# A change to a kernel

A Trainium2 kernel in raw Bass. Each change is traced through the code before it is run; then its result is given, and at the end why.

## The inputs

From the reference program:

~~~python
D_MODEL = 1024
BATCH = 1
SEQ = 256
DEPTH = 1
PLE_DIM = 256
HEAD_DIM = 64
FOX_HEADS = 8
RWKV_HEADS = 8
FOX_WIDTH = FOX_HEADS * HEAD_DIM
RWKV_WIDTH = RWKV_HEADS * HEAD_DIM
MIX_WIDTH = FOX_WIDTH + RWKV_WIDTH
Q_BLOCK = 128
DECAY_LORA = 64
ICLR_LORA = 64
GATE_LORA = 128
FOX_IN = 4 * FOX_WIDTH + FOX_HEADS
RWKV_IN = 3 * RWKV_WIDTH + DECAY_LORA + ICLR_LORA + GATE_LORA
IN_WIDTH = FOX_IN + RWKV_IN
FOX_SPLIT_IDX = (FOX_WIDTH, 2 * FOX_WIDTH, 3 * FOX_WIDTH, 4 * FOX_WIDTH)
RWKV_SPLIT_IDX = (RWKV_WIDTH, 2 * RWKV_WIDTH, 3 * RWKV_WIDTH,
                  3 * RWKV_WIDTH + DECAY_LORA, 3 * RWKV_WIDTH + DECAY_LORA + ICLR_LORA)
N_EXPERTS = 32
TOP_K = 4
EXPERT_FF = 1024
SWIGLU_LIMIT = 7.0
SWIGLU_ALPHA = 1.702
MOE_BLOCK = 256
NORM_EPS = 1e-6
GN_EPS = 64e-5
kernel_name = "fox_rwkv7_hybrid_moe_ple_block"
~~~

The reference program's inputs, by name, type and shape:

~~~text
x: float32 [1, 256, 1024]
p: float32 [1, 1, 256, 256]
mix_norm: float32 [1, 1024]
w_in: float32 [1, 1024, 3848]
fox_f_bias: float32 [1, 8]
fox_q_norm: float32 [1, 64]
fox_k_norm: float32 [1, 64]
rwkv_mu: float32 [1, 1792]
rwkv_w0: float32 [1, 512]
rwkv_w2: float32 [1, 64, 512]
rwkv_a0: float32 [1, 512]
rwkv_a2: float32 [1, 64, 512]
rwkv_g2: float32 [1, 128, 512]
rwkv_k_k: float32 [1, 512]
rwkv_k_a: float32 [1, 512]
rwkv_r_k: float32 [1, 8, 64]
rwkv_ln_w: float32 [1, 512]
rwkv_ln_b: float32 [1, 512]
w_out: float32 [1, 1024, 1024]
moe_norm: float32 [1, 1024]
w_router: float32 [1, 1024, 32]
b_router: float32 [1, 32]
w_gu: float32 [1, 32, 1024, 2048]
b_gu: float32 [1, 32, 2048]
w_down: float32 [1, 32, 1024, 1024]
b_down: float32 [1, 32, 1024]
ple_norm: float32 [1, 1024]
w_ple_gate: float32 [1, 1024, 1024]
w_ple_proj: float32 [1, 256, 1024]
final_norm: float32 [1024]
~~~

## The kernel

This version passes the check below. Parts that the changes do not touch are left out, as marked.

~~~python
from contextlib import ExitStack
import concourse.bass as bass
from concourse import mybir
F32 = mybir.dt.float32
F16 = mybir.dt.float16
I32 = mybir.dt.int32
ALU = mybir.AluOpType
ACT = mybir.ActivationFunctionType
AX = mybir.AxisListType
P = 128
D = 1024
SEQ = 256
TB = SEQ // P
KD = D // P
# ... lines 15 to 20 left out
NE = 32
TOPK = 4
# ... lines 23 to 29 left out
SLOTS = 64
NCH = SEQ // SLOTS
NITEM = NE + SEQ * TOPK // SLOTS
IW = NITEM + 1
NSLOT = 6
PW = 512
FAR = 1000.0
PLACE = (8, 9, 0, 1, 2, 10, 3, 6, 11, 7, 4, 5, 12, 13, 14)
NEXTRA = 3
PAD = -3.0e38
FOXW, RW0 = NHEAD * HD, 4 * NHEAD * HD + NHEAD
ZP = [(RW0 + 3 * FOXW, 256), (RW0 + FOXW, PW), (RW0, PW), (RW0 + 2 * FOXW, PW),
      (0, PW), (FOXW, PW), (3 * FOXW, PW), (2 * FOXW, PW)]
Z_PIECE = [0] * 2 + [1] * 4 + [2] * 4 + [3] * 4 + [4] * 4 + [5] * 4 + [6] * 4
NZ = len(Z_PIECE)
# ... lines 45 to 52 left out
CONST, NCONST = layout([("ident", P), ("blk", P), ("inclT", CH), ("strictT", CH), ("m0", CH)]
                       + [(f"m{k}T", CH) for k in range(6)]
                       + [("eye", CH), ("causal", 3 * P), ("reset", SEQ), ("tri", P), ("ones", SEQ),
                          ("iota_s", 2 * SLOTS), ("delta", NHEAD), ("iota_i", IW), ("thr", 1), ("eval", P),
# ... lines 57 to 77 left out
PE_STEPS += ["mean", "var", "xo00", "xo01", "T00", "xo10", "T01", "xo11", "T10", "lg0", "T11", "lg1", "pp0", "rank", "pp2",
             "rrT", "grT", "count", "pos", "ri", "gi", "ei"]
# ... lines 80 to 93 left out
    elif kind in ("t", "tt"):
# ... lines 95 to 107 left out
    elif kind in ("x", "y"):
        mixa += [f"{kind}{n}"]
DVE_STEPS = (["init", "hn0", "hn1"] + [f"hT{k}" for k in range(0, KD, 2)]
             + [f"sh{n}" for n in range(6)] + ["ksq", "scan"] + [f"sh{n}" for n in range(6, 10)] + ["kmax", "kk", "bprod"]
             + [f"sh{n}" for n in range(10, 14)] + ["tildes"]
             + mixv + ["wr", "cent", "vsq", "mix", "xo00", "xo01", "half0", "T00", "xo10", "half1", "T01", "xo11",
                       "sel0", "sel1", "rt", "top", "gr", "rr", "rrT", "valid", "oh", "tabs"])
# ... lines 115 to 118 left out
def fox_rwkv7_moe_ple(nc, t, out):
    with ExitStack() as ctx:
        def sb(name, shape, dt=F32):
            return ctx.enter_context(nc.sbuf_tensor(name, shape, dt))
        def sem(name):
            return ctx.enter_context(nc.semaphore(name))
        PS = ctx.enter_context(nc.psum_tensor("PS", [P, 8, 512], F32))
        PSF = PS[:, :, :].rearrange("p b n -> p (b n)")
        ring = sb("ring", [P, NSLOT, KD * PW])
        con = sb("con", [P, NCONST])
        prm = sb("prm", [P, NPARAM])
        xq = sb("xq", [P, TB * D])
        hT = sb("hT", [P, KD, SEQ])
        B = sb("B", [P, 15, D])
# ... lines 133 to 140 left out
        S = sb("S", [P, 2, NJ * HD])
        XU = sb("XU", [P, 2, NJ * HD])
        WC = sb("WC", [P, NJ * NC])
        col = sb("col", [P, 32])
        epsc = sb("epsc", [P, 4])
        EI = sb("EI", [1, 64], I32)
        RI = sb("RI", [P, IW, TB])
        GI = sb("GI", [P, IW, TB])
        bT = FG[:, :, :].rearrange("p a b -> p (a b)")[0:2 * NE, :]
        def c_(name):
            return con[:, CONST[name][0]:CONST[name][1]]
# ... lines 152 to 161 left out
            return PS[:, b, 0:w]
        def banks16(b):
            return PSF[:, b * 512:b * 512 + 1024].rearrange("p (g c) -> p g c", g=16)
        def two(b):
            return PSF[:, b * 512:b * 512 + 1024]
        xs = xq[:, :].rearrange("p (b d) -> p b d", b=TB)
        QT = xq[:, 0:D].rearrange("p (j t) -> p j t", j=NJ)
        KT = xq[:, D:2 * D].rearrange("p (j t) -> p j t", j=NJ)
        hn = B[:, PLACE[0]:PLACE[0] + 2, :]
        AR = B[:, PLACE[10]:PLACE[10] + 2, :].rearrange("p a n -> p (a n)").rearrange("p (g s c) -> p g s c", g=16, s=2)
        rzf = rz[:, :, :].rearrange("p a b -> p (a b)")[:, 0:1024]
        att = rz[:, :, :].rearrange("p a b -> p (a b)")[:, 0:768].rearrange("p (s n) -> p s n", s=2)
        lzf = LZ[:, :, :].rearrange("p a b -> p (a b)")[:, 0:384]
        mixT = hT
# ... lines 176 to 184 stand in the diff
        ht2 = hT[:, :, :].rearrange("p a b -> p (a b)")
        bdn = con[:, CONST["blk"][0]:CONST["blk"][0] + D]
        e_g, e_s, e_l, e_act = (ht2[:, 512 * a:512 * a + 512] for a in range(4))
        fv2 = FV[:, :, :].rearrange("p a b -> p (a b)")
        xT, aT = fv2[:, 0:512], fv2[:, 512:1024]
        PM = rzf[:, 0:TB * SLOTS].rearrange("p (b t) -> p b t", b=TB)
        PG = rzf[:, 128:128 + 2 * TB * SLOTS].rearrange("p (b t) -> p b t", b=TB)
        GTs = rzf[:, 512:768]
        OHB = rzf[0:2 * NE, 768:768 + SLOTS]
        ysb = B[:, 14, 0:512]
        Xg = B[:, 14, 512:1024]
        LG = S[:, 1, 0:72].rearrange("p (b e) -> p b e", b=TB)
        LGR = S[:, 1, 72:144].rearrange("p (b e) -> p b e", b=TB)
        TOP = S[:, 1, 144:160].rearrange("p (b n) -> p b n", b=TB)
        CQ, CK, CKh = lora[:, 0:SEQ], lora[:, SEQ:2 * SEQ], lora[:, 2 * SEQ:3 * SEQ]
        tmp8 = rzf[0:8, 0:768].rearrange("p (s t) -> p s t", s=3)
        R = S[:, 0, :].rearrange("p (s e) -> p s e", e=NE)
        RR = aT.rearrange("p (s e) -> p s e", e=NE)
        RRT, GRT = lora[:, 0:SEQ], lora[:, SEQ:2 * SEQ]
        SEL4 = lora[:, 2 * SEQ:3 * SEQ].rearrange("p (b n) -> p b n", b=TB)
        OH = lora[:, 768:768 + IW]
        EF = lora[:, 848:848 + IW]
        s_x = [sem(f"x{b}_landed") for b in range(TB)]
        s_in = sem("constants_landed")
        s_aux = sem("small_weights_landed")
        s_slot = [sem(f"slot{i}_landed") for i in range(NSLOT)]
# ... lines 211 to 217 stand in the diff
        s_gf = sem("final_gain_landed")
        s_pe = sem("tensor_steps_done")
        s_dve = sem("vector_steps_done")
        s_act = sem("scalar_steps_done")
        s_vl = sem("vector_op_done")
        s_al = sem("scalar_op_done")
        s_used = sem("expert_pieces_used")
        s_sel = sem("selection_built")
        s_ohb = sem("expert_one_hot_built")
        s_gath = sem("tokens_gathered")
        s_xg = sem("gathered_tokens_in_sbuf")
        s_xtp = sem("gathered_tokens_transposed")
        s_xT = sem("transposed_tokens_in_sbuf")
        s_gtp = sem("gate_matrix_transposed")
        s_gt = sem("gate_matrix_in_sbuf")
        s_glu = sem("glu_clamped")
        s_sig = sem("glu_sigmoid_done")
        s_eact = sem("expert_activation_done")
        s_atp = sem("activation_transposed")
        s_aT = sem("transposed_activation_in_sbuf")
        s_ysb = sem("expert_output_in_sbuf")
        s_scat = sem("expert_output_added")
        s_tpe = sem("tail_tensor_steps_done")
        s_tdve = sem("tail_vector_steps_done")
        s_tact = sem("tail_scalar_steps_done")
        s_out = sem("output_stored")
# ... lines 244 to 263 left out
        @block.sync
        def _(sp):
            for b in range(TB):
                sp.dma_start(xs[:, b, :], t["x"][:, b * D:(b + 1) * D]).then_inc(s_x[b], 16)
            sp.dma_start(con[:, :], t["con"]).then_inc(s_in, 16)
            sp.dma_start(prm[:, :], t["prm"]).then_inc(s_in, 16)
            def piece(n, src, cols):
                sp.dma_start(ring[:, n % NSLOT, 0:KD * cols], src).then_inc(s_slot[n % NSLOT], 16)
            for n in range(NSLOT):
                piece(n, t[f"wz{n}"], ZP[n][1])
                if n == 0:
                    sp.dma_start(lora[:, :], t["lora"]).then_inc(s_aux, 16)
                    sp.dma_start(wff[:, :, :], t["wff"].rearrange("p (k n) -> p k n", k=KD)).then_inc(s_aux, 16)
# ... lines 277 to 283 stand in the diff
            piece(6, t["wz6"], PW)
            after(5)
            piece(7, t["wz7"], PW)
            after(9)
            first_item(2)
            after(13)
            first_item(3)
            after(17)
            sp.dma_start(ring[:, 4, :], t["wo"][0]).then_inc(s_slot[4], 16)
            after(21)
            sp.dma_start(ring[:, 5, :], t["wo"][1]).then_inc(s_slot[5], 16)
            after(25)
            first_item(0)
            after(NZ + 2)
            first_item(1)
            sp.wait_ge(s_pe, pe_at[f"sc{NHEAD - 1}"])
# ... lines 300 to 344 stand in the diff
            sp.wait_ge(s_tact, tact_at["out10"])
            store(1, 0)
            sp.wait_ge(s_tdve, tdve_at["out11"])
            store(1, 1)
            sp.wait_ge(s_tact, tact_at["out01"])
            store(0, 1)
            sp.wait_ge(s_tdve, tdve_at["out00"])
            store(0, 0)
            sp.wait_ge(s_out, 16 * 4)
        @block.tensor
        def _(pe):
            def fin(mm, name):
                finish(mm, "pe", name)
            ident = c_("ident")
            blk = c_("blk")
# ... lines 360 to 368 left out
            def z(n, halves=(0, 1)):
# ... lines 370 to 376 left out
                first = n >= NZ or n == 0 or Z_PIECE[n - 1] != piece
                if first and n != NZ:
                    pe.wait_ge(s_slot[piece % NSLOT], 16 * (piece // NSLOT + 1))
# ... lines 380 to 382 left out
                w = ring[:, piece % NSLOT, 0:KD * width].rearrange("p (k c) -> p k c", k=KD)
# ... lines 384 to 419 left out
            def per_head(b0, lhs, rhs, n=CH):
                for g in range(16):
                    for h2 in range(2):
                        rows = slice(64 * h2, 64 * h2 + 64)
                        f = PSF[rows, b0 * 512 + g * n:b0 * 512 + (g + 1) * n]
                        mm = pe.matmul(f, lhs(rows, g), rhs(rows, g), start=True, stop=True)
# ... lines 426 to 499 left out
            def state(kind, c):
                def both(b0, pairs):
                    for j in range(NJ):
                        g = j * NC + c
                        for i, (lhs, rhs) in enumerate(pairs):
                            for h2 in range(2):
                                rows = slice(64 * h2, 64 * h2 + 64)
                                mm = pe.matmul(PS[rows, b0, j * 64:(j + 1) * 64], lhs(rows, g, j), rhs(rows, g, j),
                                               start=(i == 0), stop=(i == len(pairs) - 1))
# ... lines 509 to 545 left out
            def w_out(b, q, ks):
                w = ring[:, 4 + q, :].rearrange("p (k c) -> p k c", k=KD)
# ... lines 548 to 555 left out
            pe.wait_ge(s_slot[4], 32)
# ... lines 557 to 559 left out
            pe.wait_ge(s_slot[5], 32)
# ... lines 561 to 593 left out
            def project_late(b):
                for k in range(2):
                    mm = pe.matmul(bank(6 + b), pTt[:, k, b * P:(b + 1) * P], wproj1[k], start=(k == 0), stop=(k == 1))
# ... lines 597 to 599 left out
            pe.matmul(PS[:, 4, 0:NE], c_("tri"), R[:, 2, :], start=True, stop=True)
            pe.matmul(PS[:, 4, NE:2 * NE], c_("ones")[:, 0:P], R[:, 2, :], start=True, stop=False)
# ... lines 602 to 605 left out
            fin(pe.matmul(PS[:, 4, NE:2 * NE], c_("tri"), R[:, 3, :], start=False, stop=True), "rank")
# ... lines 607 to 609 left out
            def overflow_rows():
# ... lines 611 to 617 left out
                fin(mm, "grT")
                for b in range(TB):
                    mm = pe.matmul(PS[:, 5, 0:1], SEL4[:, b, :], c_("ones")[:, 0:1], start=(b == 0), stop=(b == 1))
                fin(mm, "count")
            def overflow_places():
                pe.wait_ge(s_dve, dve_at["valid"])
                fin(pe.matmul(PS[:, 0, 0:1], c_("tri"), col[:, 20:21], start=True, stop=True), "pos")
            def overflow_tables():
                pe.wait_ge(s_dve, dve_at["oh"])
                pe.wait_ge(s_act, act_at["grT"])
                for b in range(TB):
                    mm = pe.matmul(PS[:, 4, b * 64:b * 64 + IW], RRT[:, b * P:(b + 1) * P], OH, start=True, stop=True)
                fin(mm, "ri")
                for b in range(TB):
# ... lines 632 to 638 stand in the diff
                    for q in range(2):
                        rows = slice(NE * (2 * q + b), NE * (2 * q + b) + NE)
                        pe.matmul(bank(2 * q + b), GRT[rows, b * P:(b + 1) * P], bdn[rows, q * 512:(q + 1) * 512],
                                  start=True, stop=True)
            def gather(n):
                pe.wait_ge(s_sel, n)
                for b in range(TB):
                    for h in range(2):
                        mm = pe.matmul(PS[64 * h:64 * h + 64, 6, :], PM[:, b, :], xs[:, b, 512 * h:512 * h + 512],
                                       start=(b == 0), stop=(b == TB - 1))
                mm.then_inc(s_gath, 1)
            def turn(n):
                pe.wait_ge(s_xg, n)
                for c in range(4):
                    mm = pe.transpose(PS[:, 6, c * P:(c + 1) * P], Xg[:, c * P:(c + 1) * P], ident)
                mm.then_inc(s_xtp, 1)
            def scatter():
                for b in range(TB):
                    for q in range(2):
                        rows = slice(64 * q, 64 * q + 64)
                        mm = pe.matmul(bank(2 * q + b), GTs[rows, b * P:(b + 1) * P], ysb[rows, :],
                                       start=False, stop=False, skip_group_check=True)
                mm.then_inc(s_scat, 1)
            def scatter_last():
                for b in range(TB):
                    for q in range(2):
                        rows = slice(64 * q, 64 * q + 64)
# ... lines 666 to 681 stand in the diff
                                       start=(first and k == 0), stop=(q % 2 == 1 and k == 3))
                mm.then_inc(s_used, 1)
# ... lines 684 to 690 stand in the diff
                    for s in range(2):
                        pe.matmul(PS[64 * h:64 * h + 64, 6 + s, :], OHB[NE * s:NE * s + NE, :],
                                  bT[NE * s:NE * s + NE, 512 * h:512 * h + 512], start=True, stop=False)
                def former():
                    pe.wait_ge(s_ysb, i)
                    pe.wait_ge(s_gt, i)
                    scatter()
                def gate_matrix():
                    pe.wait_ge(s_glu, i + 1)
                    for b in range(TB):
                        mm = pe.transpose(PS[:, 5, b * P:(b + 1) * P], PG[:, b, :], ident)
                    mm.then_inc(s_gtp, 1)
                for q in range(4):
# ... lines 704 to 710 stand in the diff
                    former()
                if not last:
                    gate_matrix()
                if last:
                    pe.wait_ge(s_ple1, 32)
                    project_late(0)
                pe.wait_ge(s_eact, i + 1)
                for c in range(4):
                    mm = pe.transpose(PS[:, 7, c * P:(c + 1) * P], e_act[:, c * P:(c + 1) * P], ident)
                mm.then_inc(s_atp, 1)
# ... lines 721 to 742 stand in the diff
            project_late(1)
            def last_transposes(b, q):
                pe.wait_ge(s_tdve, tdve_at[f"x3{b}{q}"])
                for k in range(4):
                    a = (4 * q + k) * P
                    mm = pe.transpose(PS[:, 4 + q, k * P:(k + 1) * P], xs[:, b, a:a + P], ident)
                finish(mm, "tpe", f"t{b}{q}")
            def gates(b, q, ks, c0=0, c1=PW):
                w = wgate[:, q, :].rearrange("p (k c) -> p k c", k=KD)
                for k in ks:
                    mm = pe.matmul(PS[:, 2 * q + b if c0 == 0 else 4, 0:c1 - c0], hT[:, k, b * P:(b + 1) * P], w[:, k, c0:c1],
                                   start=(k == 0), stop=(k == KD - 1))
                return mm
            last_transposes(0, 0)
# ... lines 757 to 772 left out
        def _(act):
            chain = [0]
            def link(ins):
                chain[0] += 1
                ins.then_inc(s_al, 1)
                act.wait_ge(s_al, chain[0])
            def fin(ins, name):
                finish(ins, "act", name)
# ... lines 781 to 784 left out
            def inverse_root(dst, ss, bias):
                link(act.activation(dst, ss, ACT.Ln, bias=bias, scale=1.0 / D))
# ... lines 787 to 832 left out
            link(act.activation(flat(7), flat(7), ACT.Ln, scale=2.0 ** 30))
# ... lines 834 to 839 left out
            fin(act.activation(flat(5), two(4), ACT.Copy), "g")
# ... lines 841 to 844 left out
            fin(act.activation(flat(3), two(4), ACT.Copy), "vp")
            def rsqrt(dst, src, eps_col):
                link(act.activation(dst, src, ACT.Ln, bias=eps_col, scale=1.0 / HD))
                return act.activation(dst, dst, ACT.Exp, scale=-0.5)
            for kind, n in MIX_ORDER:
# ... lines 850 to 859 left out
                elif kind in ("bp", "kp"):
                    i, b0 = {"bp": (6, 6), "kp": (7, 4)}[kind]
                    pe_done(f"{kind}0")
                    fin(act.activation(flat(i), two(b0), ACT.Copy), kind)
                elif kind == "qss":
                    pe_done("qss0")
                    fin(rsqrt(rzf, two(0), eps), "qrs")
                elif kind == "kss":
                    pe_done("kss0")
                    fin(rsqrt(rzf, two(2), eps), "krs")
                elif kind == "q":
                    pe_done(f"q{n}")
                    fin(act.activation(flat(4), two(4), ACT.Copy), f"q{n}")
# ... lines 873 to 892 left out
            fin(rsqrt(flat(1), two(6), epsc[:, 1:2]), "gsd")
# ... lines 894 to 918 left out
            def projected(b):
                pe_done(f"pp{2 * b}")
                fin(act.activation(PP[:, b, 0:PW], bank(2 + b), ACT.Copy), f"pp{2 * b}")
# ... lines 922 to 931 left out
            def item(i, last=False):
                act.wait_ge(s_glu, i + 1)
                act.activation(e_s, e_g, ACT.Sigmoid, scale=SALPHA).then_inc(s_sig, 1)
                act.wait_ge(s_atp, i + 1)
                act.activation(aT, bank(7), ACT.Copy).then_inc(s_aT, 1)
                if not last:
                    gathered(i + 2)
                act.wait_ge(s_used, 6 * i + 6)
                act.activation(ysb, bank(4), ACT.Copy).then_inc(s_ysb, 1)
            item(0)
            act.wait_ge(s_dve, dve_at["tabs"])
            last_item = act.value_load(EI[0:1, NITEM + 1:NITEM + 2], min_val=NE - 1, max_val=NITEM - 1)
            with act.Fori(1, last_item) as i:
                item(i)
            item(last_item, last=True)
            def fin_t(ins, name):
                finish(ins, "tact", name)
            def square(name, n, src, at):
                fin_t(act.activation(junk[:, at:at + src.shape[-1]], src, ACT.Square, accum_out=col[:, n:n + 1]), name)
            def transposed(b):
# ... lines 952 to 956 left out
                for q in range(2):
                    act.wait_ge(s_tdve, tdve_at[f"x3{b}{q}"])
                    square(f"sq{b}{q}", 2 * b + q, xs[:, b, q * PW:(q + 1) * PW], PW * (2 * b + q))
            def root(name, dst, ss, bias):
                fin_t(act.activation(dst, ss, ACT.Ln, bias=bias, scale=1.0 / D), f"ln{name}")
                act.wait_ge(s_tact, tact_at[f"ln{name}"])
                fin_t(act.activation(dst, dst, ACT.Exp, scale=-0.5), f"rstd{name}")
            def gated(g, b, c0, c1, bank_, at):
                act.wait_ge(s_tpe, tpe_at[f"gate{g}"])
                fin_t(act.activation(gate[:, b * D + c0:b * D + c1], PS[:, bank_, at:at + c1 - c0],
                                     ACT.Sigmoid, scale=col[:, 4 + b:5 + b]), f"gate{g}")
            def squared(g, b, c0, c1):
                act.wait_ge(s_tdve, tdve_at[f"x4{g}"])
                square(f"sq{g}", 20 + g, xs[:, b, c0:c1], 4 * PW + (PW * g if g < 3 else 3 * PW))
# ... lines 971 to 992 left out
            fin_t(act.activation(col[:, 14:15], col[:, 21:22], ACT.Ln, bias=col[:, 18:19], scale=1.0 / D), "lnA")
            act.wait_ge(s_tdve, tdve_at["sq4"])
            fin_t(act.activation(col[:, 15:16], col[:, 24:25], ACT.Ln, bias=col[:, 19:20], scale=1.0 / D), "lnB")
# ... lines 996 to 999 left out
            fin_t(act.activation(xs[:, 1, 0:PW], xs[:, 1, 0:PW], ACT.Copy, scale=col[:, 15:16]), "out10")
            fin_t(act.activation(xs[:, 0, PW:D], xs[:, 0, PW:D], ACT.Copy, scale=col[:, 14:15]), "out01")
        @block.vector
        def _(v):
            chain = [0]
            def link(ins):
                chain[0] += 1
                ins.then_inc(s_vl, 1)
                v.wait_ge(s_vl, chain[0])
            def fin(ins, name):
                finish(ins, "dve", name)
                v.wait_ge(s_dve, dve_at[name])
# ... lines 1012 to 1017 left out
            def bc(name, g=16):
                return c_(name).unsqueeze(1).to_broadcast([P, g, CH])
# ... lines 1020 to 1032 left out
            def shift(n):
                dst = LZ[:, n, :] if n < 2 else b4((1, 0, 2)[(n - 2) // 4])[:, (n - 2) % 4, :]
                act_done(f"z{n}")
                link(tt(dst, rz[:, n % 4, 0:SEQ], rz[:, n % 4, 1:SEQ + 1], ALU.subtract))
                fin(v.scalar_tensor_tensor(out=dst, in0=dst, scalar=p_("mu", n), in1=rz[:, n % 4, 1:SEQ + 1],
                                           op0=ALU.mult, op1=ALU.add), f"sh{n}")
# ... lines 1039 to 1042 left out
            link(ins)
            fin(tt(flat(7), flat(6), flat(6), ALU.mult), "ksq")
            act_done("swaa")
            for j in range(NJ):
                ins = v.tensor_tensor_scan(b4(8)[:, j, :], c_("reset"), b4(3)[:, j, :], 0.0, ALU.mult, ALU.add)
            link(ins)
# ... lines 1049 to 1052 left out
            fin(v.tensor_scalar(flat(7), two(6), 1e-24, None, ALU.max), "kmax")
            act_done("nk")
            fin(tt(flat(6), flat(6), flat(7), ALU.mult), "kk")
            for j in range(NJ):
                ins = v.tensor_scalar(b4(10)[:, j, :], b4(4)[:, j, :], -1.0, p_("k_a", j), ALU.add, ALU.mult)
            link(ins)
            link(v.scalar_tensor_tensor(out=flat(1), in0=flat(10), scalar=1.0, in1=flat(1),
                                        op0=ALU.add, op1=ALU.mult))
            for j in range(NJ):
                ins = v.scalar_tensor_tensor(out=b4(7)[:, j, :], in0=b4(0)[:, j, :], scalar=p_("r_k", j),
# ... lines 1063 to 1072 left out
            link(tt(flat(4), flat(4), flat(6), ALU.mult))
            link(tt(flat(4), flat(4), flat(8), ALU.mult))
            pe_done("bn")
            fin(tt(flat(0), two(6), flat(2), ALU.mult), "tildes")
            def blocks4():
                return PSF[:, 2048:4096].rearrange("p (g s c) -> p g s c", g=16, s=2)
            def normalise(off, name, scale, step):
                link(tt(xq[:, off:off + D], xq[:, off:off + D], rzf, ALU.mult))
                fin(v.tensor_scalar(xq[:, off:off + D], xq[:, off:off + D], p_(name), scale, ALU.mult, ALU.mult), step)
# ... lines 1082 to 1091 left out
            for kind, n in MIX_ORDER:
                if kind == "z" and n == NZ:
                    link(v.memset(lora[:, 0:2 * SEQ], 0.0))
# ... lines 1095 to 1098 left out
                    link(v.tensor_scalar(tmp8[:, 1, :], tmp8[:, 0, :], -1.0, None, ALU.mult))
                    link(tt(tmp8[:, 1, :], tmp8[:, 0, :], tmp8[:, 1, :], ALU.max))
                    fin(v.tensor_scalar(tmp8[:, 2, :], tmp8[:, 0, :], 0.0, None, ALU.min), "ffabs")
                elif kind == "z" and n == NZ - 3:
                    act_done(f"z{n}")
                    fin(tt(rzf, xq[:, 0:D], xq[:, 0:D], ALU.mult), "qsq")
                elif kind == "z" and n == NZ + 1:
                    act_done("ffl")
                    link(tt(tmp8[:, 0, :], tmp8[:, 2, :], tmp8[:, 1, :], ALU.subtract))
                    link(v.tensor_tensor_scan(CQ[0:8, :], c_("ones")[0:8, :], tmp8[:, 0, :], 0.0, ALU.mult, ALU.add))
# ... lines 1109 to 1113 left out
                elif kind == "qss":
                    act_done("qrs")
                    normalise(0, "qn", HD ** -0.5, "qn")
                    fin(tt(rzf, xq[:, D:2 * D], xq[:, D:2 * D], ALU.mult), "ksqf")
                elif kind == "kss":
                    act_done("krs")
                    normalise(D, "kn", 1.0, "kn")
# ... lines 1121 to 1128 left out
                elif kind == "aa":
                    pe_done("aa0")
                    tt(b16(8), banks16(4), bc("m0"), ALU.mult)
                    link(tt(b16(14), b16(9), bc("m0T"), ALU.mult))
                    tt(b16(8), b16(8), bc("eye"), ALU.add)
                    fin(tt(b16(14), b16(14), bc("eye"), ALU.add), "aa")
# ... lines 1135 to 1137 left out
                elif kind == "t":
                    pe_done(f"t{n}")
                    fin(tt(flat(8), two(6), flat(8), ALU.add), f"t{n}")
                elif kind == "tt":
                    pe_done(f"tt{n}")
                    fin(tt(flat(14), two(4), flat(14), ALU.add), f"tt{n}")
                elif kind == "sc":
# ... lines 1145 to 1148 left out
                    link(tt(a, PS[:, n % 2, 0:3 * P], c_("causal"), ALU.add))
                    v.tensor_reduce(col[:, m:m + 1], a[:, 0:P], AX.X, ALU.max)
                    link(v.tensor_reduce(col[:, m + 1:m + 2], a[:, P:3 * P], AX.X, ALU.max))
# ... lines 1152 to 1154 left out
                elif kind == "pt":
                    act_done(f"p{n}")
                    a, u = att[:, n % 2, :], 26 + 2 * (n % 2)
                    link(v.reciprocal(col[:, u:u + 2], col[:, u:u + 2]))
                    v.tensor_scalar(a[:, 0:P], a[:, 0:P], col[:, u:u + 1], None, ALU.mult)
                    fin(v.tensor_scalar(a[:, P:3 * P], a[:, P:3 * P], col[:, u + 1:u + 2], None, ALU.mult), f"pr{n}")
                elif kind == "o" and n % 2:
# ... lines 1162 to 1164 left out
                    fin(v.scalar_tensor_tensor(out=mixT[:, j, :], in0=FG[:, j, :], scalar=1.0, in1=PS[:, 3, 0:SEQ],
                                               op0=ALU.add, op1=ALU.mult), f"o{n}")
# ... lines 1167 to 1169 left out
                elif kind == "d":
# ... lines 1171 to 1173 left out
                    link(tt(S[:, (n + 1) % 2, :], PS[:, 7, 0:256], S[:, n % 2, :], ALU.add))
# ... lines 1175 to 1182 left out
            fin(v.scalar_tensor_tensor(out=flat(8), in0=two(4), scalar=-1.0 / HD, in1=flat(8),
                                       op0=ALU.mult, op1=ALU.add), "cent")
            fin(tt(flat(1), flat(8), flat(8), ALU.mult), "vsq")
            act_done("gsd")
            link(tt(flat(8), flat(8), flat(1), ALU.mult))
            for j in range(NJ):
                ins = v.tensor_scalar(b4(8)[:, j, :], b4(8)[:, j, :], p_("ln_w", j), p_("ln_b", j), ALU.mult, ALU.add)
            link(ins)
            link(tt(flat(8), flat(8), flat(0), ALU.add))
            fin(tt(mixT[:, NJ:2 * NJ, :], b4(8), b4(5), ALU.mult), "mix")
            v.wait_ge(s_x2, 16)
            def add_mix(b, q):
                pe_done(f"xo{b}{q}")
                dst = xs[:, b, q * 512:(q + 1) * 512]
                fin(tt(dst, bank(2 * q + b), dst, ALU.add), f"xo{b}{q}")
# ... lines 1198 to 1201 left out
            def half_mean(b):
                act_done(f"sq{b}0")
                fin(v.tensor_scalar(col[:, 6 + b:7 + b], col[:, 2 * b:2 * b + 1], 1.0 / D, EPS, ALU.mult, ALU.add), f"half{b}")
            SEL, EX, RT = R[:, 2:4, :], R[:, 4:6, :], R[:, 6:8, :]
            def choose(b):
                act_done(f"rx{b}")
                pe_done(f"lg{b}")
                link(v.scalar_tensor_tensor(out=LG[:, b, 0:NE], in0=PS[:, b, 0:NE], scalar=col[:, 4 + b:5 + b], in1=brt[:, :],
                                            op0=ALU.mult, op1=ALU.add))
                link(v.max(TOP[:, b, :], LG[:, b, 0:NE]))
                link(v.memset(TOP[:, b, TOPK:8], PAD))
                link(v.match_replace(LGR[:, b, :], TOP[:, b, :], LG[:, b, :], PAD))
# ... lines 1214 to 1224 left out
            def tab(T, i, b):
                return T[:, i, b:b + 1] if isinstance(i, int) else T[:, bass.ds(i, 1), b]
            def select(i):
                for b in range(TB):
                    ins = v.tensor_scalar(PM[:, b, :], c_("iota_s")[:, 0:SLOTS], tab(RI, i, b), col[:, 4 + b:5 + b],
                                          ALU.is_equal, ALU.mult)
                ins.then_inc(s_sel, 1)
            def one_hot(i):
                e = float(i) if isinstance(i, int) else EF[0:2 * NE, bass.ds(i, 1)]
                v.tensor_scalar(OHB, c_("eval")[0:2 * NE, 0:SLOTS], e, None, ALU.is_equal).then_inc(s_ohb, 1)
# ... lines 1235 to 1242 left out
            fin(v.scalar_tensor_tensor(out=RT, in0=PS[:, 4, 0:2 * NE].rearrange("p (b e) -> p b e", b=TB), scalar=FAR,
                                       in1=SEL, op0=ALU.add, op1=ALU.mult), "rt")
            for b in range(TB):
                ins = v.tensor_scalar(PM[:, b, :], c_("iota_s")[:, 0:SLOTS], RT[:, b, 0:1], col[:, 4 + b:5 + b],
                                      ALU.is_equal, ALU.mult)
# ... lines 1248 to 1251 left out
            link(tt(EX, EX, SEL, ALU.mult))
            link(v.tensor_reduce(col[:, 14:16], EX, AX.X, ALU.add))
            link(v.reciprocal(col[:, 16:18], col[:, 14:16]))
            for b in range(TB):
                ins = v.tensor_scalar(EX[:, b, :], EX[:, b, :], col[:, 16 + b:17 + b], None, ALU.mult)
            link(ins)
            v.tensor_copy(GI[:, 0:NE, :].rearrange("p e b -> p b e"), EX)
            for b in range(TB):
                v.tensor_copy(RR[:, 8 + 4 * b:12 + 4 * b, :], EX[:, b, :].unsqueeze(1).to_broadcast([P, NCH, NE]))
                ins = v.tensor_copy(SEL4[:, b, :].rearrange("p (c e) -> p c e", c=NCH),
                                    SEL[:, b, :].unsqueeze(1).to_broadcast([P, NCH, NE]))
            fin(ins, "gr")
            for b in range(TB):
                ins = tt(RR[:, 4 * b:4 * b + 4, :], RT[:, b, :].unsqueeze(1).to_broadcast([P, NCH, NE]),
                         c_("far").rearrange("p (c e) -> p c e", c=NCH), ALU.add)
            fin(ins, "rr")
            gathered_turned(1)
            def overflow_places():
                pe_done("rrT")
                fin(v.tensor_copy(RRT, PS[:, 2, 0:SEQ]), "rrT")
                pe_done("count")
                fin(v.tensor_scalar(col[:, 20:21], PS[:, 5, 0:1], c_("thr"), None, ALU.is_gt), "valid")
# ... lines 1274 to 1287 stand in the diff
                if not last:
                    select(i + 1)
                for b in range(TB):
                    v.tensor_scalar(PG[:, b, :], c_("iota_s"), tab(RI, i, b), tab(GI, i, b),
                                    ALU.is_equal, ALU.mult)
                if first:
                    overflow_places()
                v.wait_ge(s_used, 6 * i + 2)
                if not last:
                    one_hot(i + 1)
                v.tensor_scalar(e_g, bank(6), LIMIT, None, ALU.min).then_inc(s_glu, 1)
                if first:
                    overflow_one_hot()
                v.wait_ge(s_sig, i + 1)
                tt(e_s, e_g, e_s, ALU.mult)
                if first:
                    overflow_tables()
                v.wait_ge(s_used, 6 * i + 4)
                v.tensor_scalar(e_l, bank(7), LIMIT, -LIMIT, ALU.min, ALU.max).then_inc(s_vl, 1)
                v.wait_ge(s_vl, i + (base + 1))
                v.scalar_tensor_tensor(out=e_act, in0=e_l, scalar=1.0, in1=e_s, op0=ALU.add, op1=ALU.mult)\
                    .then_inc(s_eact, 1)
                v.wait_ge(s_gtp, i + 1)
                if not first:
                    v.wait_ge(s_scat, i)
# ... lines 1313 to 1319 stand in the diff
            with v.Fori(1, last_item) as i:
                item(i)
            item(last_item, last=True)
            def fin_t(ins, name):
                finish(ins, "tdve", name)
                v.wait_ge(s_tdve, tdve_at[name])
            def add_experts(b, q):
                v.wait_ge(s_tpe, tpe_at[f"s{b}"])
                dst = xs[:, b, q * PW:(q + 1) * PW]
                fin_t(tt(dst, bank(2 * q + b), dst, ALU.add), f"x3{b}{q}")
            def last_turned(b):
                v.wait_ge(s_tpe, tpe_at[f"t{b}0"])
                a = PARAM["ple"][0]
# ... lines 1333 to 1340 left out
            for b in range(TB):
                v.wait_ge(s_tact, tact_at[f"sq{b}0"])
                fin_t(v.tensor_scalar(col[:, 12 + b:13 + b], col[:, 2 * b:2 * b + 1], 1.0 / D, EPS, ALU.mult, ALU.add), f"half{b}")
            def gated(g, b, c0, c1):
                sig = gate[:, b * D + c0:b * D + c1]
                p = PP[:, b, c0:c1] if c0 < PW else PS[:, 6 + b, c0 - PW:c1 - PW]
                v.wait_ge(s_tact, tact_at[f"gate{g}"])
                v.wait_ge(s_tpe, tpe_at["pl1"])
                fin_t(tt(sig, p, sig, ALU.mult), f"gp{g}")
                fin_t(tt(xs[:, b, c0:c1], xs[:, b, c0:c1], sig, ALU.add), f"x4{g}")
            def apply_gain(b, q, name):
                dst = xs[:, b, q * PW:(q + 1) * PW]
                fin_t(tt(dst, dst, gfin[:, q * PW:(q + 1) * PW], ALU.mult), name)
            def scaled(b, q, name):
                dst = xs[:, b, q * PW:(q + 1) * PW]
                fin_t(v.scalar_tensor_tensor(out=dst, in0=dst, scalar=col[:, 14 + b:15 + b], in1=gfin[:, q * PW:(q + 1) * PW],
# ... lines 1357 to 1360 left out
            fin_t(v.tensor_scalar(col[:, 18:19], col[:, 20:21], 1.0 / D, EPS, ALU.mult, ALU.add), "part0")
# ... lines 1362 to 1369 left out
            fin_t(tt(col[:, 19:20], col[:, 22:23], col[:, 23:24], ALU.add), "sum1")
            fin_t(v.tensor_scalar(col[:, 19:20], col[:, 19:20], 1.0 / D, EPS, ALU.mult, ALU.add), "part1")
            gated(4, 1, 768, 1024)
            last = xs[:, 1, 768:1024]
            fin_t(v.scalar_tensor_tensor(out=gate[:, 0:256], in0=last, scalar=1.0, in1=last, op0=ALU.mult, op1=ALU.mult,
# ... lines 1375 to 1378 left out
def constants(np):
# ... lines 1380 to 1396 left out
    put("ones", 1.0)
# ... lines 1398 to 1400 left out
    put("iota_i", np.arange(IW)[None, :])
# ... lines 1402 to 1406 left out
def kernel(**inputs):
# ... lines 1408 to 1430 left out
    host = {"x": chunks(a["x"][0]), "con": constants(np), "prm": prm,
            "lora": np.concatenate([np.concatenate([a["rwkv_w2"][0], a["rwkv_a2"][0]], 0), a["rwkv_g2"][0]], 1),
            "wff": chunks(w_in[:, 4 * FOXW:4 * FOXW + NHEAD]), "wr": chunks(a["w_router"][0]),
            "brt": rep(a["b_router"]), "gfin": rep(a["final_norm"]),
            "pT": chunks(a["p"][0, 0].T), "wproj": np.stack([chunks(a["w_ple_proj"][0][:, q * PW:(q + 1) * PW]) for q in range(2)]),
            "wo": np.stack([chunks(a["w_out"][0][:, q * PW:(q + 1) * PW]) for q in range(2)]),
            "wgate": np.stack([chunks(a["w_ple_gate"][0][:, q * PW:(q + 1) * PW]) for q in range(2)])}
# ... lines 1438 to 1440 left out
    dn = a["w_down"][0].reshape(NE, 2, 4, P, D).transpose(0, 1, 3, 2, 4).reshape(NE, 2, P, 4 * D)
    host["we"] = np.concatenate([gu, dn], 1)
# ... lines 1443 to 1450 left out
    out = nc.dram_tensor("out_0", (SEQ, D), F32, kind="ExternalOutput").ap()
    fox_rwkv7_moe_ple(nc, t, out.rearrange("(b p) d -> p b d", p=P))
    r = run(nc, [arrays], core_ids=[0])
    return r.results[0]["out_0"].reshape(1, SEQ, D)
~~~

## The check

Each version is built for the chip and then run in the instruction-level simulator with its race detector on. The run must end, and the outputs must be finite and agree with the reference within bounds. A version can fail by a data race, a semaphore race, a deadlock, NaN or inf, wrong values, a read of memory that it has not written, or a refusal by the build. The simulator fills memory that was never written with NaN and refuses most reads of bytes that still belong to an earlier tile.

## Change 1, to the kernel above

~~~diff
--- before.py
+++ after.py
@@ -176,9 +176,9 @@
         PP = B[:, 12:14, :]
         extra = [B[:, 4 * a:4 * a + 4, :].rearrange("p a n -> p (a n)") for a in range(NEXTRA)]
         h2T = B[:, 12:14, :].rearrange("p a n -> p (a n)").rearrange("p (k t) -> p k t", k=KD)
-        wgate = ring[:, 0:2, :]
-        gfin = ring[:, 2, 0:D]
-        gate, junk = ring[:, 3, 0:2 * D], ring[:, 4, :]
+        wgate = ring[:, 3:5, :]
+        gfin = ring[:, 5, 0:D]
+        gate, junk = ring[:, 0, 0:2 * D], ring[:, 1, :]
         wproj0 = hT[:, :, :].rearrange("p a b -> p (a b)")[:, 0:2 * PW].rearrange("p (k n) -> p k n", k=2)
         wproj1 = LZ[:, :, :].rearrange("p a b -> p (a b)"), lora[:, 0:PW]
         pTt = XU[:, :, :].rearrange("p a n -> p (a n)").rearrange("p (k t) -> p k t", k=2)
@@ -211,7 +211,8 @@
         s_bd = sem("b_down_landed")
         s_x2 = sem("x_again_landed")
         s_bt = sem("expert_bias_landed")
-        s_extra = [sem(f"extra{a}_landed") for a in range(NEXTRA)]
+        s_we = [sem(f"expert_piece{q}_landed") for q in range(6)]
+        s_odd = [sem(f"odd_expert_piece{q}_landed") for q in range(3, 6)]
         s_ple = sem("layer_projection_landed")
         s_ple1 = sem("layer_projection_second_half_landed")
         s_gate = [sem(f"gate_weights{q}_landed") for q in range(2)]
@@ -277,7 +278,7 @@
                     sp.dma_start(wr[:, :, :], t["wr"].rearrange("p (k n) -> p k n", k=KD)).then_inc(s_aux, 16)
                     sp.dma_start(brt[:, :], t["brt"]).then_inc(s_aux, 16)
             def first_item(q):
-                sp.dma_start(ring[:, q, :], t["we"][0, q]).then_inc(s_slot[q], 16)
+                sp.dma_start(ring[:, q, :], t["we"][0, q]).then_inc(s_we[q], 16)
             def after(n):
                 sp.wait_ge(s_pe, pe_at[f"z{n}"])
             after(1)
@@ -300,45 +301,47 @@
             sp.dma_start(xq[:, :], t["x"]).then_inc(s_x2, 16)
             sp.wait_ge(s_pe, pe_at[f"y{NC - 1}"])
             for a in range(2):
-                sp.dma_start(extra[a], t["we"][1, 3 + a]).then_inc(s_extra[a], 16)
+                sp.dma_start(extra[a], t["we"][1, 3 + a]).then_inc(s_odd[a], 16)
             sp.wait_ge(s_dve, dve_at[f"o{NHEAD - 1}"])
             sp.dma_start(bT, t["bT"]).then_inc(s_bt, 16)
             sp.wait_ge(s_pe, pe_at["var"])
             sp.dma_start(bdn, t["bdn"]).then_inc(s_bd, 16)
             sp.dma_start(pTt.rearrange("p k t -> p (k t)"), t["pT"]).then_inc(s_ple, 16)
             sp.wait_ge(s_dve, dve_at["mix"])
-            sp.dma_start(extra[2], t["we"][1, 5]).then_inc(s_extra[2], 16)
+            sp.dma_start(extra[2], t["we"][1, 5]).then_inc(s_odd[2], 16)
             sp.wait_ge(s_pe, pe_at["xo10"])
             first_item(4)
             sp.wait_ge(s_pe, pe_at["xo11"])
             sp.dma_start(wproj0.rearrange("p k n -> p (k n)"), t["wproj"][0]).then_inc(s_ple, 16)
             first_item(5)
-            def expert_piece(i, q):
-                sp.dma_start(ring[:, q, :], t["we"][i, q]).then_inc(s_slot[q], 16)
-            for q in range(3):
+            def place(q, odd):
+                return extra[q - 3] if odd and q >= 3 else ring[:, q, :]
+            def landed(q, odd):
+                return s_odd[q - 3] if odd and q >= 3 else s_we[q]
+            for q in range(6):
                 sp.wait_ge(s_used, q + 1)
-                expert_piece(1, q)
-            for q in range(3, 6):
-                sp.wait_ge(s_used, q + 1)
-                expert_piece(2, q)
-            for q in range(3):
-                sp.wait_ge(s_used, 6 + q + 1)
-                expert_piece(2, q)
-                if q == 0:
-                    for k in range(2):
-                        sp.dma_start(wproj1[k], t["wproj"][1, :, k * PW:(k + 1) * PW]).then_inc(s_ple1, 16)
+                sp.dma_start(place(q, q < 3), t["we"][1 if q < 3 else 2, q]).then_inc(landed(q, q < 3), 16)
+            sp.wait_ge(s_used, 7)
+            for k in range(2):
+                sp.dma_start(wproj1[k], t["wproj"][1, :, k * PW:(k + 1) * PW]).then_inc(s_ple1, 16)
             sp.wait_ge(s_dve, dve_at["tabs"])
-            last_item = sp.value_load(EI[0:1, NITEM + 1:NITEM + 2], min_val=NE - 1, max_val=NITEM - 1)
-            with sp.Fori(2, last_item) as i:
-                e = sp.value_load(EI[0:1, bass.ds(i + 1, 1)], min_val=0, max_val=NE - 1)
-                for q in range(6):
-                    sp.wait_ge(s_used, 6 * i + (q + 1))
-                    sp.dma_start(ring[:, q, :], t["we"][bass.ds(e, 1), q, :, :].rearrange("a p n -> (a p) n"))\
-                        .then_inc(s_slot[q], 16)
+            pairs = sp.value_load(EI[0:1, NITEM + 2:NITEM + 3], min_val=NE // 2 - 2, max_val=NITEM // 2 - 2)
+            last_pair = pairs + 1
+            def stage(i, odd, qs=range(6)):
+                e = [sp.value_load(EI[0:1, bass.ds(i + a, 1)], min_val=0, max_val=NE - 1) for a in range(1 + (len(qs) > 3))]
+                for q in qs:
+                    sp.wait_ge(s_used, 6 * i + (q - 5))
+                    sp.dma_start(place(q, odd == (q < 3)), t["we"][bass.ds(e[q // 3], 1), q, :, :].rearrange("a p n -> (a p) n"))\
+                        .then_inc(landed(q, odd == (q < 3)), 16)
+            with sp.Fori(0, pairs) as p:
+                stage(2 * p + 2, False)
+                stage(2 * p + 3, True)
+            stage(2 * last_pair, False)
+            stage(2 * last_pair + 1, True, range(3))
             for q in range(2):
-                sp.wait_ge(s_used, 6 * last_item + (q + 1))
+                sp.wait_ge(s_used, 12 * last_pair + (q + 4))
                 sp.dma_start(wgate[:, q, :], t["wgate"][q]).then_inc(s_gate[q], 16)
-            sp.wait_ge(s_used, 6 * last_item + 3)
+            sp.wait_ge(s_used, 12 * last_pair + 6)
             sp.dma_start(gfin, t["gfin"]).then_inc(s_gf, 16)
             def store(b, q):
                 sp.dma_start(out[:, b, q * PW:(q + 1) * PW], xs[:, b, q * PW:(q + 1) * PW]).then_inc(s_out, 16)
@@ -632,7 +635,7 @@
                     mm = pe.matmul(PS[:, 2, b * 64:b * 64 + IW], GRT[:, b * P:(b + 1) * P], OH, start=True, stop=True)
                 fin(mm, "gi")
                 pe.matmul(PS[:, 1, 0:IW], c_("eval"), OH, start=True, stop=True)
-                fin(pe.matmul(PS[0:1, 1, NITEM + 1:NITEM + 2], col[:, 20:21], c_("ones")[:, 0:1], start=True, stop=True), "ei")
+                fin(pe.matmul(PS[0:1, 1, NITEM + 1:NITEM + 2], col[:, 21:22], c_("ones")[:, 0:1], start=True, stop=True), "ei")
             def start_sums():
                 pe.wait_ge(s_bd, 16)
                 for b in range(TB):
@@ -666,16 +669,15 @@
                         mm = pe.matmul(bank(2 * q + b), GTs[rows, b * P:(b + 1) * P], ysb[rows, :],
                                        start=False, stop=False, skip_group_check=True)
                     finish(mm, "tpe", f"s{b}")
-            LANDED = (2, 2, 1, 1, 2, 2)
-            def product(i, q, bank_, lhs, first):
-                if isinstance(i, int) and i == 1 and q >= 3:
-                    weights = extra[q - 3]
-                    pe.wait_ge(s_extra[q - 3], 16)
+            def product(i, odd, q, bank_, lhs, first):
+                weights = extra[q - 3] if odd and q >= 3 else ring[:, q, :]
+                w = weights.rearrange("p (k h c) -> p k h c", k=4, h=2)
+                if q < 3:
+                    pe.wait_ge(s_we[q], 16 * i + 16)
+                elif odd:
+                    pe.wait_ge(s_odd[q - 3], 8 * i + 8)
                 else:
-                    weights = ring[:, q, :]
-                    later = q >= 3 and not (isinstance(i, int) and i == 0)
-                    pe.wait_ge(s_slot[q], 16 * i + 16 * (LANDED[q] + 1 - later))
-                w = weights.rearrange("p (k h c) -> p k h c", k=4, h=2)
+                    pe.wait_ge(s_we[q], 8 * i + 16)
                 for k in range(4):
                     for h in range(2):
                         mm = pe.matmul(PS[64 * h:64 * h + 64, bank_, :], lhs(4 * (q % 2) + k), w[:, k, h, :],
@@ -684,7 +686,7 @@
             def half_of(T):
                 return lambda k: T[:, k % 4 * P + k // 4 * SLOTS:k % 4 * P + k // 4 * SLOTS + SLOTS]
             x_of, act_of = half_of(xT), half_of(aT)
-            def item(i, first=False, last=False):
+            def item(i, odd, first=False, last=False):
                 pe.wait_ge(s_ohb, i + 1)
                 pe.wait_ge(s_xT, i + 1)
                 for h in range(2):
@@ -704,7 +706,7 @@
                     if last and q == 3:
                         former()
                         gate_matrix()
-                    product(i, q, 6 + q // 2, x_of, False)
+                    product(i, odd, q, 6 + q // 2, x_of, False)
                     if first and q < 3:
                         (overflow_rows, overflow_places, overflow_tables)[q]()
                 if not first and not last:
@@ -721,22 +723,26 @@
                 if not last:
                     gather(i + 2)
                 pe.wait_ge(s_aT, i + 1)
-                product(i, 4, 4, act_of, True)
+                product(i, odd, 4, 4, act_of, True)
                 if not last:
                     turn(i + 2)
-                product(i, 5, 4, act_of, False)
+                product(i, odd, 5, 4, act_of, False)
             gather(1)
             project(1, 1)
             turn(1)
             pe.wait_ge(s_bt, 16)
-            item(0, first=True)
+            item(0, False, first=True)
             pe.wait_ge(s_dve, dve_at["tabs"])
             start_sums()
-            item(1)
-            last_item = pe.value_load(EI[0:1, NITEM + 1:NITEM + 2], min_val=NE - 1, max_val=NITEM - 1)
-            with pe.Fori(2, last_item) as i:
-                item(i)
-            item(last_item, last=True)
+            item(1, True)
+            pairs = pe.value_load(EI[0:1, NITEM + 2:NITEM + 3], min_val=NE // 2 - 2, max_val=NITEM // 2 - 2)
+            last_pair = pairs + 1
+            with pe.Fori(0, pairs) as p:
+                item(2 * p + 2, False)
+                item(2 * p + 3, True)
+            item(2 * last_pair, False)
+            last_item = 2 * last_pair + 1
+            item(last_item, True, last=True)
             pe.wait_ge(s_ysb, last_item + 1)
             pe.wait_ge(s_gt, last_item + 1)
             scatter_last()
@@ -1274,14 +1280,17 @@
             def overflow_one_hot():
                 pe_done("pos")
                 link(v.tensor_copy(col[:, 21:22], PS[:, 0, 0:1]))
-                fin(v.tensor_scalar(OH, c_("iota_i"), col[:, 21:22], col[:, 20:21], ALU.is_equal, ALU.mult), "oh")
+                link(v.tensor_scalar(OH, c_("iota_i"), col[:, 21:22], col[:, 20:21], ALU.is_equal, ALU.mult))
+                fin(v.tensor_reduce(col[:, 21:22], OH[:, 0:IW - 1].rearrange("p (n two) -> p n two", two=2)[:, :, 0],
+                                    AX.X, ALU.add), "oh")
             def overflow_tables():
                 pe_done("ei")
                 v.tensor_copy(RI[:, NE:IW, :], PS[:, 4, 0:128].rearrange("p (b i) -> p i b", b=TB)[:, NE:IW, :])
                 v.tensor_copy(GI[:, NE:IW, :], PS[:, 2, 0:128].rearrange("p (b i) -> p i b", b=TB)[:, NE:IW, :])
                 v.tensor_copy(EF, PS[:, 1, 0:IW])
                 v.tensor_copy(EI[0:1, 0:NITEM + 1], PS[0:1, 1, 0:NITEM + 1])
-                fin(v.tensor_scalar(EI[0:1, NITEM + 1:NITEM + 2], PS[0:1, 1, NITEM + 1:NITEM + 2], -1.0, None, ALU.add),
+                v.tensor_scalar(EI[0:1, NITEM + 1:NITEM + 2], PS[0:1, 1, NITEM + 1:NITEM + 2], 2.0, -1.0, ALU.mult, ALU.add)
+                fin(v.tensor_scalar(EI[0:1, NITEM + 2:NITEM + 3], PS[0:1, 1, NITEM + 1:NITEM + 2], -2.0, None, ALU.add),
                     "tabs")
             def item(i, first=False, last=False):
                 v.wait_ge(s_gath, i + 1)
@@ -1313,7 +1322,7 @@
                 v.tensor_copy(GTs, PS[:, 5, 0:SEQ]).then_inc(s_gt, 1)
                 if not last:
                     gathered_turned(i + 2)
-            base = chain[0] + 1
+            base = chain[0] + 2
             item(0, first=True)
             assert chain[0] == base
             last_item = v.value_load(EI[0:1, NITEM + 1:NITEM + 2], min_val=NE - 1, max_val=NITEM - 1)
~~~

### Trace

1. Hunks in order.
- Views: `wgate` moves to ring 3 and 4, `gfin` to ring 5, `gate` to ring 0, `junk` to ring 1.
- Semaphores: `s_extra` becomes `s_we[0..5]` and `s_odd[0..2]`.
- `first_item` now counts on `s_we[q]`.
- SP: the extra loads count on `s_odd`. New `place`, `landed` and `stage`, a loop over pairs, and new `s_used` thresholds for `wgate` and `gfin`.
- PE "ei": the stationary operand changes from `col[:, 20:21]` to `col[:, 21:22]`.
- PE `product` and `item` take `odd`; the PE loop runs in pairs.
- DVE: an added link and a `tensor_reduce` into col 21, two EI entries (49 and 50), and `base = chain[0] + 2`.

2. Does taking the first item off `s_slot` starve another wait? Slots 0 and 1 get wz0 then wz6, and wz1 then wz7, which gives 32 each. `z` waits for `16 * (piece // NSLOT + 1)`, which is 32 for pieces 6 and 7. Slots 4 and 5 get wz plus wo, so the waits `s_slot[4], 32` and `s_slot[5], 32` still hold. No remaining printed wait needs a higher slot count.

3. Landing counts for q<3. Item 0 comes from `first_item` (16) and item 1 from the first SP loop (32). Item i then comes from `stage(i)`. PE waits `16 * i + 16`: 16, 32, 48, which matches.

4. Landing counts for q>=3. Even items: item 0 brings `s_we[q]` to 16, and item 2, loaded by the static loop with `place(q, False)`, brings it to 32. PE waits `8 * i + 16`: 16, 32, then 48 for item 4. Odd items: item 1 brings `s_odd` to 16 and item 3 to 32, while PE waits `8 * i + 8`: 16, 32. Each agrees.

5. Stages by hand. `stage(2, False)`, q=0: it waits for `s_used` >= 12-5 = 7, so item 1 has finished ring 0. `odd == (q < 3)` is False, so `EI[2]` goes to ring 0. At q=3 it waits for 10, so item 1 has finished extra 0. The comparison is True, so `EI[3]` goes to extra 0 for item 3. `stage(3, True)`, q=0: it waits for 13 and ring 0 gets item 3. At q=3 it waits for 16 (item 2's q3 used), and ring 3 gets item 4 from `EI[4]`. Each overwrite follows its last reader.

6. Could two DMAs be in flight on one semaphore, as the Trainium skill's DMA page warns? Each new load waits for `s_used` of that place's previous piece. PE issues that piece's product only after the full landing count, and the increment rides on the last matmul, which completes in order. Only one load is therefore outstanding per semaphore.

7. The end. Take pairs=14 and last_pair=15. The loop covers stages 2..29. Then `stage(30, False)` loads item 30 q<3 and item 31 q>=3, and `stage(31, True, range(3))` loads item 31 q<3. There `len(qs) > 3` is False, so one value is loaded and `e[q // 3]` uses index 0 only. PE runs items 0 and 1, loop items 2..29, then 30 and 31. No piece is missing or surplus.

8. Does the item count agree on all engines? Let X be the "ei" result. EI[49]=2X-1 is `last_item` for ACT and DVE. EI[50]=X-2 is `pairs`, and PE forms 2(X-2+1)+1=2X-1. The bounds also match: X=16 gives 14 and 31, X=24 gives 22 and 47. EI has 64 entries, so index 50 fits.

9. What is X? `OH` marks each valid candidate at its position. Direct GI filling at index e for the first 32 items requires positions to start at 0. Even columns among 0..N-1 number ceil(N/2). `OH[:, 0:IW - 1]` has 48 columns, divisible into 24 pairs, and the reduction gives [P,1]. The ones matmul sums it over partitions. For even N the last item is N-1; for odd N it is N, one padding item.

10. Is the padding item harmless? Its OH column is zero, so RI=0, GI=0, EF=0 and EI=0. `PM` then matches no slot, since `iota_s` starts at `FAR`, so the gathered rows are zero. Expert 0 weights are loaded, and `OHB` selects expert 0's bias. `PG` is multiplied by GI=0, so GTs is zero and the scatter adds zero times finite values. N<=47 stays inside RI's 49 columns, all written by the table copies. No NaN source appears.

11. DVE hazards around col 21. The skill warns that a same-engine read-after-write needs a semaphore. `link` follows the copy to col 21 and also follows the OH write, so the reduce reads settled OH. It overwrites col 21 only after its reader has finished. PE's "ei" comes after `pe.wait_ge(s_dve, dve_at["oh"])`, now attached to the reduce. The two EI writes touch different words and read only PSUM; "tabs" sits on the later one of a FIFO engine. SP, PE and ACT wait for "tabs" before loading, and DVE's `fin` waits too.

12. Chain arithmetic. Item 0 now makes two links, both before `e_l`, so `base = chain[0] + 2` matches the assert. The `e_l` increment takes s_vl to base+1, and the wait is `i + (base + 1)`, which is base+1 for i=0 and base+2 for i=1. Correct.

13. Tail buffers. The last item is odd, so ring 3..5 are last read by item 2·last_pair at counts 12·last_pair+4, +5 and +6. The SP waits are `q + 4` for ring 3 and 4, and +6 for ring 5. `gate` and `junk` lie on ring 0 and 1, read by the last item. ACT squares wait for `x3`, which follows `s{b}`, PE's final scatter; `gate` writes wait for PE gate steps that come later still. Earlier uses of `junk`, if any, are in omitted lines. The old ring 4 place held wo until xo10, which makes an early use unlikely, but that is not shown.

14. Are extras free for the whole expert loop? They cover B planes 0..11; printed tail users are `PP` (12, 13) and `ysb`/`Xg` (14). Omitted tail lines cannot be checked. `wproj1` overwrites lora[:, 0:512] after s_used >= 7, later than `start_sums` reads GRT, because PE runs that before `item(1)`.

15. Deadlock check: SP waits for s_used 7 before stage 2. Item 1 needs only pieces issued earlier, namely ring 0..2 and the initial extras. "tabs" is produced in item 0, whose loads are all issued. No cycle forms.

16. Weighing: counts, parities, end values and the padding item all close. The riskiest new access is the repeated refill of `extra`, closed by `sp.wait_ge(s_used, 6 * i + (q - 5))`. What remains is omitted users of `junk` or of B. The forecast is a pass.

Verdict before the run: it passes the check (chance of passing: 88 in 100).

### Result

The version passed the check.

## Why change 1 passed

A near version failed with a data race:

~~~text
RaceCondition: Single-core race (core 0)
READ(ring) without proper synchronization with prior op WRITE(ring) that updates expert_piece5_landed to 32, but this READ only waited on expert_piece5_landed >= 16. The prior op is SDMA packets on HWDGE queue of SP (qSPDynamicHW) engines 0,1,2,3,4,5,6,7,8,9,10,11,12,13,14,15 (#31 on engine 0).
Prior Instruction I-98 :  SP DMACopy out=[dt.float32@ring_set+20480:[[24576, 128], [1, 4096]]] in=[dt.float32@in_we_set+2621440:[[4096, 128], [1, 4096]]] queue=qSPDynamicHW mode=Copy oob_is_err=True cce_op=AluOpType.bypass single_packet=False ant_dge_precooked=True  update:S[expert_piece5_landed]+=16
[cut]
~~~

From that version to this one (the hunks that bear on the fault; 2 others are left out):

~~~diff
--- before.py
+++ after.py
@@ -213,4 +213,5 @@
         s_bt = sem("expert_bias_landed")
         s_we = [sem(f"expert_piece{q}_landed") for q in range(6)]
+        s_odd = [sem(f"odd_expert_piece{q}_landed") for q in range(3, 6)]
         s_ple = sem("layer_projection_landed")
         s_ple1 = sem("layer_projection_second_half_landed")
@@ -301,5 +302,5 @@
             sp.wait_ge(s_pe, pe_at[f"y{NC - 1}"])
             for a in range(2):
-                sp.dma_start(extra[a], t["we"][1, 3 + a]).then_inc(s_we[3 + a], 16)
+                sp.dma_start(extra[a], t["we"][1, 3 + a]).then_inc(s_odd[a], 16)
             sp.wait_ge(s_dve, dve_at[f"o{NHEAD - 1}"])
             sp.dma_start(bT, t["bT"]).then_inc(s_bt, 16)
@@ -308,5 +309,5 @@
             sp.dma_start(pTt.rearrange("p k t -> p (k t)"), t["pT"]).then_inc(s_ple, 16)
             sp.wait_ge(s_dve, dve_at["mix"])
-            sp.dma_start(extra[2], t["we"][1, 5]).then_inc(s_we[5], 16)
+            sp.dma_start(extra[2], t["we"][1, 5]).then_inc(s_odd[2], 16)
             sp.wait_ge(s_pe, pe_at["xo10"])
             first_item(4)
@@ -316,12 +317,15 @@
             def place(q, odd):
                 return extra[q - 3] if odd and q >= 3 else ring[:, q, :]
+            def landed(q, odd):
+                return s_odd[q - 3] if odd and q >= 3 else s_we[q]
             for q in range(6):
                 sp.wait_ge(s_used, q + 1)
-                sp.dma_start(place(q, q < 3), t["we"][1 if q < 3 else 2, q]).then_inc(s_we[q], 16)
+                sp.dma_start(place(q, q < 3), t["we"][1 if q < 3 else 2, q]).then_inc(landed(q, q < 3), 16)
             sp.wait_ge(s_used, 7)
             for k in range(2):
                 sp.dma_start(wproj1[k], t["wproj"][1, :, k * PW:(k + 1) * PW]).then_inc(s_ple1, 16)
             sp.wait_ge(s_dve, dve_at["tabs"])
-            last_pair = sp.value_load(EI[0:1, NITEM + 2:NITEM + 3], min_val=NE // 2 - 1, max_val=NITEM // 2 - 1)
+            pairs = sp.value_load(EI[0:1, NITEM + 2:NITEM + 3], min_val=NE // 2 - 2, max_val=NITEM // 2 - 2)
+            last_pair = pairs + 1
             def stage(i, odd, qs=range(6)):
                 e = [sp.value_load(EI[0:1, bass.ds(i + a, 1)], min_val=0, max_val=NE - 1) for a in range(1 + (len(qs) > 3))]
@@ -329,8 +333,8 @@
                     sp.wait_ge(s_used, 6 * i + (q - 5))
                     sp.dma_start(place(q, odd == (q < 3)), t["we"][bass.ds(e[q // 3], 1), q, :, :].rearrange("a p n -> (a p) n"))\
-                        .then_inc(s_we[q], 16)
-            with sp.Fori(1, last_pair) as p:
-                stage(2 * p, False)
-                stage(2 * p + 1, True)
+                        .then_inc(landed(q, odd == (q < 3)), 16)
+            with sp.Fori(0, pairs) as p:
+                stage(2 * p + 2, False)
+                stage(2 * p + 3, True)
             stage(2 * last_pair, False)
             stage(2 * last_pair + 1, True, range(3))
@@ -669,5 +673,10 @@
                 weights = extra[q - 3] if odd and q >= 3 else ring[:, q, :]
                 w = weights.rearrange("p (k h c) -> p k h c", k=4, h=2)
-                pe.wait_ge(s_we[q], 16 * i + 16)
+                if q < 3:
+                    pe.wait_ge(s_we[q], 16 * i + 16)
+                elif odd:
+                    pe.wait_ge(s_odd[q - 3], 8 * i + 8)
+                else:
+                    pe.wait_ge(s_we[q], 8 * i + 16)
                 for k in range(4):
                     for h in range(2):
~~~

The easiest place to break is the landing count for pieces 3 to 5, because item 0's ring copy and item 1's `extra` copy are both loaded before item 0 finishes. The near version counted both on `s_we[q]`. SP issued `extra[2]` first and `first_item(5)` second, so ring 5 brought the count to 32, while item 0's product waited only for `16 * i + 16`, which is 16.

The message shows this: the ring write, `in_we_set+2621440` = 5 × 524288, is expert 0's piece 5, and it "updates expert_piece5_landed to 32" against a read that waited for 16. The message is cut before the reader; likely it is item 0's `product(i, odd, 5, 4, act_of, False)`. Piece 4 had the same issue order, and the printed text does not say why 5 is the one named.

Here `s_odd` takes the `extra` copies. Before item 0's products only the ring load counts on `s_we[5]`, and `8 * i + 16` is 16. The odd wait `8 * i + 8` is 16 at item 1. Refills keep one load in flight per semaphore through `sp.wait_ge(s_used, 6 * i + (q - 5))`. The rule comes from the message and from the Trainium skill's DMA page: one semaphore per in-flight slot, since a count below the total of two transfers does not prove which one landed.

On a chip. No chip run of this version is shown, and a pass in the simulator leaves that open.

The trace in hindsight. The forecast was right. Steps 3, 4 and 6 decided it: step 4's 16, 32, 48 for even items and 16, 32 for odd ones recount correctly, and step 6 states the one-load-per-semaphore rule that the near version broke. Step 16 ranks the refill of `extra` as riskiest, whereas the near run failed at the first loads, which step 4 had counted. Step 9 rested on the unprinted `thr` and `tri`, step 10 on the unprinted `iota_s` and `eval`, and steps 13 and 14 on left-out users of `junk` and of B. The pass settles these doubts for the simulator and the inputs tried only; other item counts, 47 among them, are not shown to have been run.

To carry over. When a double-buffered load gets a second place, list every DMA that counts on each semaphore in issue order, the initial loads included, and check that each wait's value can be reached only after its own transfer has landed.
